# A change to a kernel

A Trainium2 kernel in raw Bass. Each change is traced through the code before it is run; then its result is given, and at the end why.

## The inputs

From the reference program:

~~~python
D_MODEL = 1024
BATCH = 1
SEQ = 256
DEPTH = 1
DEC_BATCH = 8
DEC_SEQ = 8
PAST_LEN = 2048
PAGE_SIZE = 128
DN_HEADS = 8
DN_DK = 128
DN_DV = 128
DN_CONV = 4
DN_CHUNK = 64
GM_WIDTH = 1024
GM_GROUPS = 8
GM_CHUNK = 128
N_EXPERTS = 32
TOP_K = 4
D_EXPERT = 1024
SWIGLU_LIMIT = 7.0
SWIGLU_ALPHA = 1.702
MOE_BLOCK = 128
PLE_DIM = 256
EPS = 1e-6
QK_W = DN_HEADS * DN_DK
V_W = DN_HEADS * DN_DV
QKV_W = 2 * QK_W + V_W
IN_SIZES = (QKV_W, DN_HEADS, DN_HEADS, V_W, GM_WIDTH, GM_WIDTH, D_MODEL, D_MODEL)
IN_COLS = sum(IN_SIZES)
kernel_name = 'hybrid_gdn_chunkmlp_moe_step'
~~~

The reference program's inputs, by name, type and shape:

~~~text
x_prompt: float32 [1, 256, 1024]
x_sample: float32 [8, 8, 1024]
state_delta: float32 [1, 8, 8, 128, 128]
state_conv: float32 [1, 8, 3, 3072]
p_prompt: float32 [1, 1, 256, 256]
p_sample: float32 [1, 8, 8, 256]
norm1_g: float32 [1, 1024]
w_in: float32 [1, 1024, 8208]
conv_w: float32 [1, 4, 3072]
a_log: float32 [1, 8]
dt_bias: float32 [1, 8]
dn_norm_g: float32 [1, 128]
w_proj_a: float32 [1, 1024, 1024]
gm_ln_g: float32 [1, 1024]
gm_ln_b: float32 [1, 1024]
gm_ws: float32 [1, 8, 128, 128]
gm_bs: float32 [1, 8, 128]
w_proj_b: float32 [1, 1024, 1024]
w_out: float32 [1, 1024, 1024]
norm2_g: float32 [1, 1024]
router_w: float32 [1, 1024, 32]
router_b: float32 [1, 32]
moe_w1: float32 [1, 32, 1024, 2048]
moe_b1: float32 [1, 32, 2048]
moe_w2: float32 [1, 32, 1024, 1024]
moe_b2: float32 [1, 32, 1024]
norm3_g: float32 [1, 1024]
ple_w: float32 [1, 256, 1024]
ple_gate_w: float32 [1, 1024, 1024]
final_norm_g: float32 [1024]
~~~

## The kernel

This version passes the check below. Parts that the changes do not touch are left out, as marked.

~~~python
from contextlib import ExitStack
import numpy as np
import concourse.bass as bass
from concourse import mybir
F32 = mybir.dt.float32
BF16 = mybir.dt.bfloat16
I32 = mybir.dt.int32
U32 = mybir.dt.uint32
ALU = mybir.AluOpType
ACT = mybir.ActivationFunctionType
AX = mybir.AxisListType
P = 128
D = 1024
KD = D // P
SEQ, DB, DS = 256, 8, 8
TOK = SEQ + DB * DS
TILES = ((0, 128), (128, 128), (256, 64))
# ... lines 18 to 22 left out
NE, TOPK = 32, 4
SLOTS = 64
MAXB = NE + TOK * TOPK // SLOTS
PLE = 256
EPS = 1e-6
LIMIT, ALPHA = 7.0, 1.702
# ... lines 29 to 60 left out
def hybrid_layer(nc, t):
    ctx = ExitStack()
    with ctx:
        sems = {}
        def sem(name):
            if name not in sems:
                sems[name] = ctx.enter_context(nc.semaphore(name))
            return sems[name]
        arena_words = 53000
        arena = ctx.enter_context(nc.sbuf_tensor("arena", [P, arena_words], F32))
# ... lines 71 to 89 left out
        x_at = region(3 * D)
# ... lines 91 to 97 left out
        def cst(name, rows=P, cols=None):
            at, n = CONST[name]
            return arena[0:rows, cst_at + at:cst_at + at + (n if cols is None else cols)]
        ident = cst("ident")
        slots = [view(a, KD, 512) for a in slot_at]
# ... lines 103 to 135 left out
        GR, S, S0x = [heads(big_at + i * 1024) for i in range(3)]
# ... lines 137 to 183 left out
        def moe(*dims):
            n = int(np.prod(dims))
            if mo[0] < big_at and mo[0] + n > v_at:
                mo[0] = big_at
            v = view(mo[0], *dims) if len(dims) > 1 else arena[:, mo[0]:mo[0] + n]
            mo[0] += n
            assert mo[0] <= small_at
            return v
        h2T = moe(KD, TOK)
        h2 = moe(3, D)
        rw = moe(KD, NE)
        rbias = moe(NE)
        b12 = moe(D + 2 * D)
        b12c = arena[:, v_at:v_at + 3 * D // 2].bitcast(BF16)
        b12s = arena[:, v_at + 3 * D // 2:v_at + 3 * D].bitcast(BF16)
# ... lines 199 to 204 left out
        mask = moe(3, NE)
        gmat = moe(3, NE)
        pos = moe(3, NE)
        etmp = moe(3, NE)
        chosen = moe(3 * TOPK * NE)
        chosen_g = moe(3 * TOPK * NE)
        logitT = moe(TOK)
        posT = moe(TOK)
        gmT = moe(TOK)
        cnt = moe(16)
        Eb = moe(SLOTS)
        Eb3 = moe(SLOTS // 2).bitcast(BF16)
        Eb3f = moe(SLOTS)
        posb = moe(3, SLOTS)
# ... lines 219 to 227 stand in the diff
        g_sb, u_sb, s_sb, a_sb = moe(512), moe(512), moe(512), moe(512)
        actT = moe(4, P)
        y_sb = moe(512)
        fng = view(slot_at[uslot3], D)
# ... lines 232 to 243 stand in the diff
            return ps[:, b:b + 2, :].rearrange("p a (h c) -> p (a h) c", c=P)[:, :, 0:n]
        G01, G23, G45 = (lambda n=P: pair(2, n)), (lambda n=P: pair(4, n)), (lambda n=P: pair(6, n))
        def blocks64(bank):
            return ps[:, bank, :].rearrange("p (h c) -> p h c", c=HB)
# ... lines 248 to 278 left out
        before = [len([c for c in range(NCH) if c % FRONT_SLOTS == s]) for s in range(6)]
        uslot = [(u + 2) % 6 for u in range(6)]
        class Chain:
# ... lines 282 to 286 left out
            def wait(self):
                self.eng.wait_ge(self.s, self.n)
            def link(self, ins):
                self(ins)
                self.wait()
        block = ctx.enter_context(nc.Block())
        @block.sync
        def _(sp):
            sp.dma_start(x[:, 0:2, :], t["x_prompt"][0].rearrange("(a p) d -> p a d", p=P)).then_inc(sem("x_in"), 16)
            sp.dma_start(x[0:64, 2, :], t["x_sample"].rearrange("b s d -> (b s) d")).then_inc(sem("x_in"), 16)
            sp.dma_start(arena[:, cst_at:cst_at + NCONST], t["consts"]).then_inc(sem("consts_in"), 16)
# ... lines 298 to 303 left out
            for c in range(FRONT_SLOTS):
                sp.dma_start(slots[c], chunk_src[c]).then_inc(landed[c], 16)
# ... lines 306 to 309 left out
            def chunk(c):
                sp.wait_ge(proj_done, free_at[c - FRONT_SLOTS])
                sp.dma_start(slots[c % FRONT_SLOTS], chunk_src[c]).then_inc(landed[c % FRONT_SLOTS], 16)
# ... lines 313 to 316 left out
            for h in range(H):
# ... lines 318 to 328 left out
                sp.dma_start(lng, t["gm_ln_g"].broadcast_to([P, D])).then_inc(sem("mlp_in"), 16)
                sp.dma_start(lnb, t["gm_ln_b"].broadcast_to([P, D])).then_inc(sem("mlp_in"), 16)
# ... lines 331 to 336 left out
            sp.dma_start(b12[0:NE, 0:2 * D], t["moe_b1"][0]).then_inc(sem("router_in"), 16)
            sp.dma_start(b12[0:NE, 2 * D:3 * D], t["moe_b2"][0]).then_inc(sem("router_in"), 16)
# ... lines 339 to 370 left out
            nb = sp.value_load(tab[0:1, 96 + NE - 1:96 + NE], min_val=1, max_val=MAXB)
            for c in range(2):
                sp.wait_ge(used[uslot[c]], nb)
                sp.dma_start(slots[uslot[c]], wg[:, :, c * 512:(c + 1) * 512]).then_inc(landed[uslot[c]], 16)
            sp.wait_ge(used[uslot[2]], nb)
            sp.dma_start(slots[uslot[2]].rearrange("p k n -> p (k n)")[:, 0:2048].rearrange("p (k n) -> p k n", k=2),
                         t["ple_w"][0].rearrange("(k p) n -> p k n", p=P)).then_inc(landed[uslot[2]], 16)
            sp.wait_ge(used[uslot[3]], nb)
            sp.dma_start(ptok[:, 0:2, :], t["p_prompt"][0, 0].rearrange("(a p) d -> p a d", p=P)).then_inc(sem("ple_in"), 16)
            sp.dma_start(ptok[0:64, 2, :], t["p_sample"][0].rearrange("b s d -> (b s) d")).then_inc(sem("ple_in"), 16)
            sp.dma_start(fng, t["final_norm_g"].rearrange("(a d) -> a d", a=1).broadcast_to([P, D])).then_inc(sem("ple_in"), 16)
# ... lines 382 to 388 left out
        def _(pool):
# ... lines 390 to 466 left out
            part0, part1 = b12s[0:NE, :], b12c[0:NE, :]
            link = lambda ins, n: (ins.then_inc(sem("bias_chain"), 1), pool.wait_ge(sem("bias_chain"), n))
            link(pool.tensor_copy(part0, b12[0:NE, :]), 1)
            link(pool.tensor_tensor(b12[0:NE, :], b12[0:NE, :], part0, ALU.subtract), 2)
            link(pool.tensor_copy(part1, b12[0:NE, :]), 3)
            pool.dma_start(b12s[32:64, :], part1).then_inc(sem("bias_moved"), 16)
            link(pool.tensor_tensor(b12[0:NE, :], b12[0:NE, :], part1, ALU.subtract), 4)
# ... lines 474 to 479 stand in the diff
                return pe.matmul(out, lhsT, rhs, start=first, stop=last, skip_group_check=True)
            pe.wait_ge(sem("consts_in"), 16)
            pe.wait_ge(sem("rows_loaded"), 16 * 6)
            pe.transpose(pj[1][:, 0:121], rows_in[0:121, :], ident[0:121, 0:121]).then_inc(sem("rows_turned"), 1)
            for g in range(6):
                for i in range(4):
                    f = 4 * g + i
                    m = pe.transpose(ps[:, 2 + g, 24 * i:24 * i + 24], sc_rows[0:24, f * P:(f + 1) * P], ident[0:24, 0:24])
# ... lines 488 to 504 left out
            def rows(n, c, tt, lhs, ks=range(KD)):
# ... lines 506 to 520 left out
            for n in range(FT):
                features(n, n // 4, n % 4, hT)
                m = n - 3
                if 0 <= m < 2 * H:
# ... lines 525 to 529 left out
                    mm(ps[:, 2 + m % 6, 0:TOK], cst("ones"), sq[m % 2], True, True).then_inc(sem("sumsq_done"), 1)
# ... lines 531 to 543 left out
            def fill(halves=2):
                for _ in range(halves):
                    n, part = divmod(filled[0], 2)
# ... lines 547 to 719 left out
            for i in range(8):
                features(N_YB + i, C_PB + i // 4, i % 4, uT)
            pe.wait_ge(sem("merged"), KD)
# ... lines 723 to 736 stand in the diff
                for tt, (t0, tn) in enumerate(TILES[:2]):
                    m = pe.transpose(h2T_bank(k)[:, t0:t0 + tn], h2[0:tn, tt, k * P:(k + 1) * P], ident)
                m.then_inc(sem("hT_done"), 1)
# ... lines 740 to 743 left out
            for k in range(KD):
                m = pe.transpose(ps[:, 6, 64 * k:64 * k + 64], h2[0:64, 2, k * P:(k + 1) * P], ident[0:64, 0:64])
# ... lines 746 to 749 left out
            m.then_inc(sem("logits_done"), 1)
            pe.wait_ge(sem("logitT_ready"), 1)
# ... lines 752 to 762 stand in the diff
            pe.wait_ge(sem("blocks_ready"), 1)
            mm(ps[0:NE, 4, 8:9], cst("tri", NE, NE), cnt[0:NE, 4:5], True, True).then_inc(sem("through_done"), 1)
# ... lines 765 to 773 stand in the diff
                mm(ps[0:tn, 7, SLOTS * tt:SLOTS * tt + SLOTS], posT[0:NE, t0:t0 + tn], Eb[0:NE, :], True, True)
# ... lines 775 to 829 stand in the diff
                for u in range(4, 6):
                    s = uslot[u]
                    w = slots[s].rearrange("p k n -> p (k n)").rearrange("p (k n) -> p k n", k=4)
                    pe.wait_ge(landed[s], e * 16 + 16 * (before[s] + 1))
# ... lines 834 to 867 stand in the diff
                tt = min(n // 2, 2)
                t0, tn = TILES[tt]
                for k in range(kn):
                    if tt < 2:
                        m = mm(ps[:, bank, :], lhsT[:, k, t0:t0 + tn], weights(k, n % 2), k == 0, k == kn - 1)
                    else:
                        for g in range(2):
                            m = mm(ps[64 * g:64 * g + 64, bank, :], lhsT[:, k, t0:t0 + tn], weights(k, g), k == 0, k == kn - 1)
                return m
            def turn_h3(ks):
                pe.wait_ge(sem("xn_ready"), 9)
                for k in ks:
                    if k >= 3:
                        odd = (k - 3) % 2
                        pe.wait_ge(sem(("hT_ready", "hT_odd_ready")[odd]), KD + odd + (k - 3) // 2 + 1)
                    for tt, (t0, tn) in enumerate(TILES):
# ... lines 884 to 893 stand in the diff
            pe.wait_ge(sem("hT_ready"), KD + KD // 2)
            pe.wait_ge(sem("hT_odd_ready"), KD + 1 + KD // 2)
            for half in range(2):
                pe.wait_ge(landed[uslot[half]], 16 * (before[uslot[half]] + NE + 1))
# ... lines 898 to 904 stand in the diff
            ACTF = nc.scalar.activation
            def rms(tt, squares):
                tn = TILES[tt][1]
                ch.link(ACTF(squares[0:tn], x[0:tn, tt, :], ACT.Square, accum_out=ssq[0:tn, tt:tt + 1]))
                ACTF(rstd[0:tn, tt:tt + 1], ssq[0:tn, tt:tt + 1], ACT.Sqrt, bias=eps_col[0:tn], scale=1.0 / D).then_inc(sem("rms_ready"), 1)
# ... lines 910 to 915 left out
            for k in range(0, KD, 2):
                act.wait_ge(sem("hT_done"), k + 1)
                ACTF(hT[:, k, :], pj[k % 2][:, 0:TOK], ACT.Copy, scale=g1[:, k:k + 1]).then_inc(sem("hT_ready"), 1)
            def silu_part(n):
# ... lines 920 to 922 left out
                ACTF(sg[n % 2][:, 0:CW], cv[n % 2][:, 0:CW], ACT.Sigmoid).then_inc(sem("sig_done"), 1)
            act.wait_ge(sem("pool_zeroed"), 3)
            for n in range(FT):
# ... lines 926 to 931 left out
                ACTF(zpad[n % 3][:, 3:3 + SEQ], pj[n % 2][:, 0:SEQ], ACT.Copy).then_inc(bank_free[n % 2], 1)
# ... lines 933 to 935 left out
                if 0 <= m < 2 * H:
                    act.wait_ge(sem("sumsq_done"), m + 1)
                    ACTF(rs[:, m, :], ps[:, 2 + m % 6, 0:TOK], ACT.Copy).then_inc(sem("ln_done"), 1)
# ... lines 939 to 948 left out
            def keep(halves=2):
                for _ in range(halves):
                    n, part = divmod(left[0], 2)
# ... lines 952 to 955 left out
                    if N_V <= n < N_MA:
# ... lines 957 to 961 left out
                        else:
                            for g in range(2):
                                c0 = 512 * half + 256 * g
                                m = ACTF(vtok[0:64, 2, c0:c0 + 256], pj[n % 2][64 * g:64 * g + 64, 0:256], ACT.Copy)
                        m.then_inc(bank_free[n % 2], 1)
                    else:
                        dst = gateT if n < N_U else uT if n < N_V else maT if n < N_MB else mbT
                        i = (n - N_GATE) % 8 if n < N_V else (n - N_MA) % 8
                        ACTF(dst[:, i, :], pj[n % 2][:, 0:TOK], ACT.Copy).then_inc(bank_free[n % 2], 1)
            ch(ACTF(rs, rs, ACT.Ln, bias=cst("eps")))
            keep()
            ch.wait()
            ACTF(rs[:, 0:H], rs[:, 0:H], ACT.Exp, bias=cst("qscale"), scale=-0.5).then_inc(sem("rs_ready"), 1)
# ... lines 975 to 982 left out
            for tt, (t0, tn) in enumerate(TILES):
# ... lines 984 to 999 left out
                for lev in range(LEVELS[tt]):
                    i = L0 + lev
                    if lev == 6:
# ... lines 1003 to 1006 left out
                        ACTF(Wd[64:128], blocks64(6)[64:128], ACT.Copy).then_inc(sem("W_ready"), 1)
                    elif lev:
                        act.wait_ge(sem("W_done"), i + 1)
                        ACTF(Wd[0:tn], blocks64(6)[0:tn], ACT.Copy).then_inc(sem("W_ready"), 1)
# ... lines 1011 to 1014 left out
                if tt < 2:
                    act.wait_ge(sem("r_done"), tt + 1)
                    ACTF(r[0:tn], G45()[0:tn], ACT.Copy).then_inc(sem("r_ready"), 1)
# ... lines 1018 to 1026 left out
                ACTF(W[0:tn], G01()[0:tn], ACT.Copy).then_inc(sem("u_ready"), 1)
                keep(4)
                act.wait_ge(sem("sumsq_done"), 2 * H + tt + 1)
                ACTF(rT[:, :, 0:tn], G01(tn), ACT.Ln, bias=cst("eps"), scale=1.0 / P).then_inc(sem("ln_done"), 1)
# ... lines 1031 to 1043 left out
            ACTF(sgm, gateT, ACT.Sigmoid).then_inc(sem("branch_sig_ready"), 1)
            spread_u(3)
            keep()
            ACTF(maT, maT, ACT.Sigmoid).then_inc(sem("branch_sig_ready"), 1)
# ... lines 1048 to 1053 left out
            ACTF(mbT, mbT, ACT.Sigmoid).then_inc(sem("branch_sig_ready"), 1)
# ... lines 1055 to 1057 left out
            ACTF(mrs, mvar, ACT.Sqrt, bias=cst("eps"), scale=1.0 / D).then_inc(sem("ln_std_ready"), 1)
            def turned(ks):
                for k in ks:
                    act.wait_ge(sem("hT_done"), KD + k // 2 * 2 + 2)
                    ACTF(h2T[:, k, 0:SEQ], h2T_bank(k), ACT.Copy, scale=g2[:, k:k + 1]).then_inc(sem("hT_ready"), 1)
            for tt in range(3):
# ... lines 1064 to 1066 left out
                rms(tt, h2[:, tt, :])
            turned((4, 5))
            act.wait_ge(sem("top_ready"), 1)
# ... lines 1070 to 1077 stand in the diff
                act.wait_ge(sem("glu_gate_ready"), b + 1)
# ... lines 1079 to 1094 stand in the diff
                ACTF(h3T[:, k, :], ps[:, H3_BANKS[k % 3], 0:TOK], ACT.Copy, scale=g3[:, k:k + 1]).then_inc(sem("hT_ready"), 1)
            for n in range(5):
# ... lines 1097 to 1103 stand in the diff
                    rms(tt, h2[:, tt, :])
        @block.vector
        def _(dve):
            ch = Chain(dve, sem("dve_chain"))
            TT, TS, STT = dve.tensor_tensor, dve.tensor_scalar, dve.scalar_tensor_tensor
            def over_heads(ap, rows, n):
                return ap.rearrange("p (a c) -> p a c", a=1).broadcast_to([rows, H, n])
# ... lines 1111 to 1114 left out
            def normalise(k, tt, dst):
# ... lines 1116 to 1118 left out
                TS(dst[0:tn, tt, :], x[0:tn, tt, :], rstd[0:tn, tt:tt + 1], None, ALU.mult).then_inc(sem("xn_ready"), 1)
# ... lines 1120 to 1125 left out
            for k in range(1, KD, 2):
                dve.wait_ge(sem("hT_done"), k + 1)
                TS(hT[:, k, :], pj[k % 2][:, 0:TOK], g1[:, k:k + 1], None, ALU.mult).then_inc(sem("hT_odd_ready"), 1)
# ... lines 1129 to 1139 left out
            for n in range(FT):
# ... lines 1141 to 1148 left out
                STT(a, z[:, TAPS - 1:TAPS - 1 + CW], g_conv[:, TAPS - 1, n:n + 1], a, ALU.mult, ALU.add).then_inc(sem("conv_done"), 1)
# ... lines 1150 to 1158 left out
            ch.wait()
# ... lines 1160 to 1182 left out
            TT(dcol, gce[:, :, 8:16], gce[:, :, 0:8], ALU.subtract).then_inc(sem("gce_ready"), 1)
            for tt, (t0, tn) in enumerate(TILES):
                L0 = sum(LEVELS[:tt])
                tri = cst("tri8" if tt == 2 else "tri", tn, tn)
# ... lines 1187 to 1216 left out
                for lev in range(LEVELS[tt]):
                    i = L0 + lev
                    last = lev == LEVELS[tt] - 1
                    if lev == 0:
                        dve.wait_ge(sem("Al_ready"), masks_before(tt) + 1)
                        dve.wait_ge(sem("W_done"), i + 1)
                        TT(XTd[0:tn], over_heads(cst("ident64", tn), tn, HB), Al[0][0:tn], ALU.subtract).then_inc(sem("XT_ready"), 1)
                        TT(Xd[0:tn], over_heads(cst("ident64", tn), tn, HB), blocks64(6)[0:tn], ALU.subtract).then_inc(sem("X_ready"), 1)
# ... lines 1225 to 1263 left out
                dve.nop().then_inc(sem("o_ready"), 1)
# ... lines 1265 to 1281 left out
            for h in range(H):
# ... lines 1283 to 1286 left out
                bank = [6, 4][h % 2]
                TT(S0[h % 4].rearrange("p b v -> p (b v)"), S0[h % 4].rearrange("p b v -> p (b v)"),
                   ps[:, bank:bank + 2, :].rearrange("p a c -> p (a c)"), ALU.add).then_inc(sem("S0_new"), 1)
# ... lines 1290 to 1300 left out
            for tt, (t0, tn) in enumerate(TILES):
                TS(vtok[0:tn, tt, :], vtok[0:tn, tt, :], msum[0:tn, tt:tt + 1], None, ALU.subtract).then_inc(sem("vc_ready"), 1)
            def norm_v(tt):
# ... lines 1304 to 1310 left out
                TT(vtok[0:tn, tt, :], vtok[0:tn, tt, :], lnb[0:tn], ALU.add).then_inc(sem("vnorm_ready"), 1)
# ... lines 1312 to 1318 left out
            TT(WT, G01(), over_heads(cst("tri"), P, P), ALU.mult).then_inc(sem("WT_ready"), 1)
            TT(WT8[0:64], G23(64)[0:64], over_heads(cst("tri8", 64, 64), 64, 64), ALU.mult).then_inc(sem("WT_ready"), 1)
# ... lines 1321 to 1341 left out
            for i in range(8):
# ... lines 1343 to 1351 left out
                TT(mixT[:, i, :], mixT[:, i, :], tmp, ALU.add).then_inc(sem("merged"), 1)
# ... lines 1353 to 1355 left out
            for half in range(2):
                for tt, (t0, tn) in enumerate(TILES):
                    n = N_WO + 3 * half + tt
                    dve.wait_ge(proj_done, n + 1)
                    if tt < 2:
                        xa = x[:, tt, 512 * half:512 * half + 512]
                        TT(xa, xa, pj[n % 2], ALU.add).then_inc(bank_free[n % 2], 1)
                    else:
# ... lines 1364 to 1366 left out
                        TT(xa, xa, pj[n % 2][0:64, 0:256], ALU.add).then_inc(bank_free[n % 2], 1)
                    if half and tt < 2:
                        normalise(2, tt, h2)
            def turned(ks):
                for k in ks:
                    dve.wait_ge(sem("hT_done"), KD + k // 2 * 2 + 2)
                    TS(h2T[:, k, 0:SEQ], h2T_bank(k), g2[:, k:k + 1], None, ALU.mult).then_inc(sem("hT_odd_ready"), 1)
            turned((2, 3, 6))
            normalise(2, 2, h2)
            turned((7,))
# ... lines 1377 to 1386 stand in the diff
            dve.wait_ge(sem("router_in"), 16 * 4)
            ex = cst("expert")
            dve.wait_ge(sem("logits_done"), 1)
            dve.tensor_copy(logitT[0:NE], ps[0:NE, 7, 0:TOK]).then_inc(sem("logitT_ready"), 1)
            dve.wait_ge(sem("logits_done"), 2)
            ch.wait()
            ch(TT(logit[0:64, 2, :], ps[0:64, 6, 2 * NE:3 * NE], rbias[0:64], ALU.add))
# ... lines 1394 to 1397 left out
            ch.wait()
            TT(gates[:, :, 0:TOPK], top8[:, :, 0:TOPK], top8[:, :, 0:1].broadcast_to([P, 3, TOPK]), ALU.subtract).then_inc(sem("top_ready"), 1)
            for tt in range(3):
                ch(dve.max_index(idx8[:, tt, :].bitcast(U32), top8[:, tt, :], logit[:, tt, :]))
            ch.wait()
# ... lines 1403 to 1407 left out
            dve.tensor_reduce(mask, choices(chosen).rearrange("p t k e -> p t e k"), AX.X, ALU.add).then_inc(sem("mask_ready"), 1)
            dve.wait_ge(sem("gexp_ready"), 1)
            ch.link(dve.tensor_reduce(gsum.rearrange("p (t a) -> p t a", a=1), gates[:, :, 0:TOPK], AX.X, ALU.add))
            ch.link(dve.reciprocal(gsum, gsum))
            ch.link(TT(gates[:, :, 0:TOPK], gates[:, :, 0:TOPK], gsum.rearrange("p (t a) -> p t a", a=1).broadcast_to([P, 3, TOPK]), ALU.mult))
            ch.link(TT(choices(chosen_g), choices(chosen),
                       gates[:, :, 0:TOPK].rearrange("p t (k e) -> p t k e", e=1).broadcast_to([P, 3, TOPK, NE]), ALU.mult))
            ch.link(dve.tensor_reduce(gmat, choices(chosen_g).rearrange("p t k e -> p t e k"), AX.X, ALU.add))
            dve.wait_ge(sem("mask_ready"), 1)
            dve.wait_ge(sem("rank_done"), 1)
            q = slice(0, NE)
            ch.link(dve.tensor_copy(cnt[q, 8:9], ps[q, 4, 0:1]))
            ch.link(TS(cnt[q, 0:4], cst("thr", NE), cnt[q, 8:9], None, ALU.is_lt))
            ch.link(dve.tensor_reduce(cnt[q, 9:10], cnt[q, 0:4], AX.X, ALU.add))
            TS(cnt[q, 4:5], cnt[q, 9:10], 1.0, None, ALU.add).then_inc(sem("blocks_ready"), 1)
# ... lines 1423 to 1431 stand in the diff
            ch.link(TT(cnt[q, 6:7], cnt[q, 5:6], cnt[q, 4:5], ALU.subtract))
            ch.link(TS(cnt[q, 7:8], cnt[q, 6:7], float(SLOTS), None, ALU.mult))
            ch.link(TS(Eb3f[q], cst("block", NE), cnt[q, 5:6], None, ALU.is_lt))
            ch.link(STT(Eb[q], cst("block", NE), cnt[q, 6:7], Eb3f[q], ALU.is_ge, ALU.mult))
            for i in range(3):
                m = dve.tensor_copy(Eb3[32 * i:32 * i + 32, :], Eb[q])
                ch(m)
            ch.wait()
# ... lines 1440 to 1446 stand in the diff
                ch(STT(posb[R, tt, :], cst("block", tn), -float(SLOTS), ps[R, 7, SLOTS * tt:SLOTS * tt + SLOTS], ALU.mult, ALU.add))
                ch(dve.tensor_copy(gateb[R, tt, :], ps[R, 7, 256 + SLOTS * tt:256 + SLOTS * tt + SLOTS]))
# ... lines 1449 to 1462 stand in the diff
                for tt, (t0, tn) in enumerate(TILES):
# ... lines 1464 to 1488 stand in the diff
                dve.wait_ge(sem("hT_done"), 2 * KD + 1 + k + 1)
                TS(h3T[:, k, :], ps[:, H3_BANKS[k % 3], 0:TOK], g3[:, k:k + 1], None, ALU.mult).then_inc(sem("hT_odd_ready"), 1)
            for n in range(5):
                tt = min(n // 2, 2)
                tn = TILES[tt][1]
                dve.wait_ge(sem("ple_sig_ready"), n + 1)
                dve.wait_ge(sem("ple_done"), n + 1)
                s_ = [g_sb, u_sb][n % 2]
                ch.link(TT(s_, s_, ps[:, PLE_BANKS[n], :], ALU.mult))
                if tt < 2:
                    xa = x[:, tt, 512 * (n % 2):512 * (n % 2) + 512]
                    TT(xa, xa, s_, ALU.add).then_inc(sem("ple_added"), 1)
                else:
# ... lines 1502 to 1504 left out
                    TT(xb, xb, ple_moved, ALU.add).then_inc(sem("ple_added"), 1)
# ... lines 1506 to 1531 left out
~~~

## The check

Each version is built for the chip and then run in the instruction-level simulator with its race detector on. The run must end, and the outputs must be finite and agree with the reference within bounds. A version can fail by a data race, a semaphore race, a deadlock, NaN or inf, wrong values, a read of memory that it has not written, or a refusal by the build. The simulator fills memory that was never written with NaN and refuses most reads of bytes that still belong to an earlier tile.

## Change 1, to the kernel above

~~~diff
--- before.py
+++ after.py
@@ -219,9 +219,10 @@
         gateb = moe(3, SLOTS)
         tabf = moe(160)
         tab = moe(160).bitcast(I32)
-        Psel = moe(3, SLOTS)
+        Psel1 = moe(3, SLOTS)
+        Psel = moe(3, SLOTS // 2).bitcast(BF16)
         Pg = moe(3, P)
-        PgT = moe(3 * P)
+        PgT = moe(TOK)
         xsel = moe(512)
         xselT = moe(KD, SLOTS)
         Ebc = moe(SLOTS // 2).bitcast(BF16)
@@ -232,12 +233,20 @@
         ptok = view(slot_at[uslot3] + D, 3, PLE)
         pT = moe(2, TOK)
         h3T = h2T
-        LAST_BANKS = (6, 0, 2)
-        P_BANKS = (5, 3)
-        PLE_BANKS = (4, 5, 6, 7, 2)
-        H3_BANKS = (0, 1, 3)
+        GATE_B, TURN_B, UP_B = 5, 6, 7
+        P_BANKS = (5, 6)
+        PLE_BANKS = (5, 6, 7, 0, 1)
+        H3_BANKS = (2, 3, 4)
+        GATE_BANKS = (2, 3)
+        part_words = D // 2
+        h2_parts = arena[:, x_at:x_at + 6 * part_words].bitcast(BF16).rearrange("p (t i d) -> p t i d", t=2, i=3)
+        sample_parts = [b12[:, i * part_words:(i + 1) * part_words].bitcast(BF16) for i in range(3)]
         ple_moved = y_sb[0:64]
         assert mo[0] <= small_at, (mo[0], small_at)
+        def part_of(tt, i):
+            if tt < 2:
+                return h2_parts[:, tt, i, :]
+            return sample_parts[(0, 2, 1)[i]][0:64, :]
         ps = ctx.enter_context(nc.psum_tensor("ps", [P, 8, 512], F32))
         pj = [ps[:, 0, :], ps[:, 1, :]]
         def pair(b, n=P):
@@ -474,6 +483,11 @@
             pool.wait_ge(sem("bias_moved"), 16)
             link(pool.tensor_copy(part1, b12[0:NE, :]), 5)
             pool.dma_start(b12s[64:96, :], part1).then_inc(sem("bias_moved"), 16)
+            pool.wait_ge(sem("sel_done"), 1)
+            for i in range(2):
+                for tt, (t0, tn) in enumerate(TILES):
+                    pool.wait_ge(sem("part_ready"), 3 * i + tt + 1)
+                    pool.tensor_tensor(h2[0:tn, tt, :], h2[0:tn, tt, :], part_of(tt, i)[0:tn], ALU.subtract).then_inc(sem("bias_chain"), 1)
         @block.tensor
         def _(pe):
             def mm(out, lhsT, rhs, first, last):
@@ -723,14 +737,20 @@
             for half in range(2):
                 for tt in range(3):
                     rows(N_WO + 3 * half + tt, C_WO + half, tt, mixT)
-            def select(value, tiles=(0, 1, 2)):
-                pe.wait_ge(sem("psel_ready"), value)
-                for tt in tiles:
-                    tn = TILES[tt][1]
+            def select_first():
+                pe.wait_ge(sem("psel_ready"), 1)
+                for tt, (t0, tn) in enumerate(TILES):
                     for g in range(2):
-                        m = mm(ps[64 * g:64 * g + 64, 3, :], Psel[0:tn, tt, :], h2[0:tn, tt, 512 * g:512 * g + 512], tt == 0, tt == 2)
-                if tt == 2:
-                    m.then_inc(sem("sel_done"), 1)
+                        m = mm(ps[64 * g:64 * g + 64, TURN_B, :], Psel1[0:tn, tt, :], h2[0:tn, tt, 512 * g:512 * g + 512], tt == 0, tt == 2)
+                m.then_inc(sem("sel_done"), 1)
+            def select(value):
+                pe.wait_ge(sem("psel_ready"), value * 2 - 1)
+                rows = [(Psel[:, tt, :], h2_parts[:, tt, i, :]) for tt in range(2) for i in range(3)]
+                rows += [(Psel[:, 2, :], sample_parts[0]), (Psel[0:64, 2, :], sample_parts[1][0:64, :])]
+                for i, (pick, part) in enumerate(rows):
+                    for g in range(2):
+                        m = mm(ps[64 * g:64 * g + 64, TURN_B, :], pick, part[:, 512 * g:512 * g + 512], i == 0, i == len(rows) - 1)
+                m.then_inc(sem("sel_done"), 1)
             pe.wait_ge(sem("xn_ready"), 5)
             pe.wait_ge(sem("router_in"), 16 * 4)
             for k in range(KD):
@@ -752,11 +772,14 @@
             for tt, (t0, tn) in enumerate(TILES):
                 m = pe.transpose(ps[0:tn, 6, NE * tt:NE * tt + NE], logitT[0:NE, t0:t0 + tn], ident[0:NE, 0:NE])
             m.then_inc(sem("logits_done"), 1)
+            for tt in range(2):
+                for g in range(2):
+                    mm(ps[:, 2 * tt + g, :], ident, x[:, tt, 512 * g:512 * g + 512], True, True)
             pe.wait_ge(sem("mask_ready"), 1)
             for tt, (t0, tn) in enumerate(TILES):
                 for s in range(tt + 1):
                     lhs = cst("before", tn, tn) if s == tt else cst("ones", P, tn)
-                    m = mm(ps[0:tn, 3, NE * tt:NE * tt + NE], lhs, mask[0:TILES[s][1], s, :], s == 0, s == tt)
+                    m = mm(ps[0:tn, 5, NE * tt:NE * tt + NE], lhs, mask[0:TILES[s][1], s, :], s == 0, s == tt)
             for tt, (t0, tn) in enumerate(TILES):
                 m = mm(ps[0:NE, 4, 0:1], mask[0:tn, tt, :], cst("ones", tn, 1), tt == 0, tt == 2)
             m.then_inc(sem("rank_done"), 1)
@@ -765,9 +788,9 @@
             pe.wait_ge(sem("rank_ready"), 3)
             for tt, (t0, tn) in enumerate(TILES):
                 pe.transpose(ps[0:NE, 5, t0:t0 + tn], pos[0:tn, tt, :], ident[0:tn, 0:tn])
-                m = pe.transpose(ps[0:NE, 6, t0:t0 + tn], gmat[0:tn, tt, :], ident[0:tn, 0:tn])
+                m = pe.transpose(ps[0:NE, 7, t0:t0 + tn], gmat[0:tn, tt, :], ident[0:tn, 0:tn])
             m.then_inc(sem("rankT_done"), 1)
-            select(1, (0,))
+            select_first()
             pe.wait_ge(sem("E_ready"), 1)
             pe.wait_ge(sem("rankT_ready"), 2)
             for tt, (t0, tn) in enumerate(TILES):
@@ -775,55 +798,57 @@
                 mm(ps[0:tn, 7, 256 + SLOTS * tt:256 + SLOTS * tt + SLOTS], gmT[0:NE, t0:t0 + tn], Eb[0:NE, :], True, True)
             mm(ps[0:1, 4, 128:192], cst("eid", NE), Eb[0:NE, :], True, True)
             mm(ps[0:1, 4, 192:224], cnt[0:NE, 5:6], ident[0:NE, 0:NE], True, True).then_inc(sem("perblock_done"), 1)
-            select(1, (1, 2))
             def turn_rows(value):
                 pe.wait_ge(sem("xsel_ready"), value)
                 for j in range(4):
-                    m = pe.transpose(ps[:, 5, P * j:P * j + P], xsel[:, P * j:P * j + P], ident)
+                    m = pe.transpose(ps[:, TURN_B, P * j:P * j + P], xsel[:, P * j:P * j + P], ident)
                 m.then_inc(sem("xT_done"), 1)
-            def combine(tt, y_value, free_value):
-                t0, tn = TILES[tt]
-                if tt == 0:
-                    pe.wait_ge(sem("ysb_ready"), y_value)
-                    pe.wait_ge(sem("pgT_ready"), y_value)
-                pe.wait_ge(sem("comb_free"), free_value)
+            def combine(ready):
+                pe.wait_ge(sem("ysb_ready"), ready)
+                pe.wait_ge(sem("pgT_ready"), ready)
+                for tt in range(2):
+                    for g in range(2):
+                        mm(ps[:, 2 * tt + g, :], PgT[64 * g:64 * g + 64, P * tt:P * tt + P], y_sb[64 * g:64 * g + 64, :], False, True)
                 for g in range(2):
-                    m = mm(ps[:, 6 + g, :], PgT[64 * g:64 * g + 64, t0:t0 + P], y_sb[64 * g:64 * g + 64, :], True, True)
+                    m = mm(ps[64 * g:64 * g + 64, 4, :], PgT[64 * g:64 * g + 64, 2 * P:TOK], y_sb[64 * g:64 * g + 64, :], False, True)
                 m.then_inc(sem("comb_done"), 1)
             turn_rows(1)
             pe.wait_ge(sem("tables_ready"), 1)
+            for g in range(2):
+                m = mm(ps[64 * g:64 * g + 64, 4, :], ident[0:64, 0:64], x[0:64, 2, 512 * g:512 * g + 512], True, True)
+            m.then_inc(sem("pgT_done"), 1)
             nb = pe.value_load(tab[0:1, 96 + NE - 1:96 + NE], min_val=1, max_val=MAXB)
-            pe.nop().then_inc(sem("pgT_done"), 1)
             pe.wait_ge(sem("bias_moved"), 32)
             pe.wait_ge(sem("bias_chain"), 5)
+            block_expert = pe.alloc_register("block_expert")
+            pe.reg_mov(block_expert, 0)
             with pe.Fori(0, nb) as b:
-                e = pe.value_load(tab[0:1, bass.ds(b, 1)], min_val=0, max_val=NE - 1)
-                hid_free = sem("hid_free")
-                pe.wait_ge(hid_free, b + 1)
+                e = pe.snap(block_expert, min_val=0, max_val=NE - 1)
                 pe.wait_ge(sem("xselT_ready"), b + 1)
                 for u in range(4):
                     s = uslot[u]
                     w = slots[s].rearrange("p k n -> p (k n)").rearrange("p (k n) -> p k n", k=2)
                     pe.wait_ge(landed[s], e * 16 + 16 * (before[s] + 1))
-                    for kk in range(2):
-                        k = 2 * u + kk
-                        for part in range(2):
+                    for part, bank in enumerate((GATE_B, UP_B)):
+                        if u == 0 and part == 1:
+                            pe.wait_ge(sem("ysb_ready"), b + 1)
+                        for kk in range(2):
+                            k = 2 * u + kk
                             for g in range(2):
                                 c0 = 1024 * part + 512 * g
-                                m = mm(ps[64 * g:64 * g + 64, part, :], xselT[:, k, :], w[:, kk, c0:c0 + 512], k == 0, False)
+                                m = mm(ps[64 * g:64 * g + 64, bank, :], xselT[:, k, :], w[:, kk, c0:c0 + 512], k == 0, False)
                     m.then_inc(used[s], 1)
-                    if u < 3:
-                        combine(u, b + 1, b * 3 + u + 1)
                 pe.wait_ge(sem("ebc_ready"), b + 1)
-                for part in range(2):
+                for part, bank in enumerate((GATE_B, UP_B)):
                     for g in range(2):
                         c0 = 1024 * part + 512 * g
-                        m = mm(ps[64 * g:64 * g + 64, part, :], Ebc[0:96, :], b12s[0:96, c0:c0 + 512], False, True)
+                        m = mm(ps[64 * g:64 * g + 64, bank, :], Ebc[0:96, :], b12s[0:96, c0:c0 + 512], False, True)
                 m.then_inc(sem("hid_done"), 1)
+                combine(b + 1)
                 select(b + 2)
                 pe.wait_ge(sem("act_ready"), b + 1)
                 for j in range(4):
-                    m = pe.transpose(ps[:, 4, P * j:P * j + P], a_sb[:, P * j:P * j + P], ident)
+                    m = pe.transpose(ps[:, GATE_B, P * j:P * j + P], a_sb[:, P * j:P * j + P], ident)
                 m.then_inc(sem("actT_done"), 1)
                 turn_rows(b + 2)
                 pe.wait_ge(sem("actT_ready"), b + 1)
@@ -834,34 +859,25 @@
                     for kk in range(4):
                         k = 4 * (u - 4) + kk
                         for g in range(2):
-                            m = mm(ps[64 * g:64 * g + 64, 2, :], actT[:, k % 4, 64 * (k // 4):64 * (k // 4) + 64],
+                            m = mm(ps[64 * g:64 * g + 64, UP_B, :], actT[:, k % 4, 64 * (k // 4):64 * (k // 4) + 64],
                                    w[:, kk, 512 * g:512 * g + 512], k == 0, False)
                     m.then_inc(used[s], 1)
+                pe.reg_mov(block_expert, pe.value_load(tab[0:1, bass.ds(b + 1, 1)], min_val=0, max_val=NE - 1))
                 for g in range(2):
                     c0 = 2048 + 512 * g
-                    m = mm(ps[64 * g:64 * g + 64, 2, :], Ebc[0:96, :], b12s[0:96, c0:c0 + 512], False, True)
+                    m = mm(ps[64 * g:64 * g + 64, UP_B, :], Ebc[0:96, :], b12s[0:96, c0:c0 + 512], False, True)
                 m.then_inc(sem("y_done"), 1)
+                pe.wait_ge(sem("xselT_ready"), b + 2)
                 pe.wait_ge(sem("pg_ready"), b + 1)
                 for tt, (t0, tn) in enumerate(TILES):
-                    m = pe.transpose(ps[:, 4, t0:t0 + tn], Pg[0:tn, tt, :], ident[0:tn, 0:tn])
+                    m = pe.transpose(ps[:, TURN_B, t0:t0 + tn], Pg[0:tn, tt, :], ident[0:tn, 0:tn])
                 m.then_inc(sem("pgT_done"), 1)
+            combine(nb + 1)
             pe.wait_ge(sem("ple_in"), 48)
-            pe.wait_ge(sem("xselT_ready"), nb + 1)
-            pe.wait_ge(sem("xsel_ready"), nb + 1)
             for k in range(2):
                 for tt, (t0, tn) in enumerate(TILES):
                     m = pe.transpose(ps[:, P_BANKS[k], t0:t0 + tn], ptok[0:tn, tt, k * P:(k + 1) * P], ident[0:tn, 0:tn])
             m.then_inc(sem("pT_done"), 1)
-            pe.wait_ge(sem("ysb_ready"), nb + 1)
-            pe.wait_ge(sem("pgT_ready"), nb + 1)
-            for tt, (t0, tn) in enumerate(TILES):
-                if tt < 2:
-                    pe.wait_ge(sem(("comb_free", "hid_free")[tt]), (nb * 3 + 1, nb + 1)[tt])
-                else:
-                    pe.wait_ge(sem("pT_ready"), 2)
-                for g in range(2):
-                    m = mm(ps[:, LAST_BANKS[tt] + g, :], PgT[64 * g:64 * g + 64, t0:t0 + P], y_sb[64 * g:64 * g + 64, :], True, True)
-                m.then_inc(sem("comb_done"), 1)
             pe.wait_ge(landed[uslot[2]], 16 * (before[uslot[2]] + NE + 1))
             wp = slots[uslot[2]].rearrange("p k n -> p (k n)")[:, 0:2048].rearrange("p (k n) -> p k n", k=2)
             def ple_products(n, bank, lhsT, weights, kn):
@@ -884,10 +900,11 @@
                         m = pe.transpose(ps[:, H3_BANKS[k % 3], t0:t0 + tn], h2[0:tn, tt, k * P:(k + 1) * P], ident[0:tn, 0:tn])
                     m.then_inc(sem("hT_done"), 1)
             for n in range(5):
-                if n == 2:
-                    pe.wait_ge(sem("comb_free"), nb * 3 + 2)
+                if n == 0:
+                    pe.wait_ge(sem("pT_ready"), 2)
+                elif n == 3:
+                    pe.wait_ge(sem("x_summed"), 1)
                 elif n == 4:
-                    pe.wait_ge(sem("comb_free"), nb * 3 + 4)
                     turn_h3(range(3))
                 ple_products(n, PLE_BANKS[n], pT, lambda k, g: wp[:, k, 512 * g:512 * g + 512], 2).then_inc(sem("ple_done"), 1)
             turn_h3(range(3, KD))
@@ -898,7 +915,7 @@
             for n in range(5):
                 if n >= 2:
                     pe.wait_ge(sem("ple_sig_ready"), n - 1)
-                ple_products(n, n % 2, h3T, lambda k, g: slots[uslot[g]][:, k, :], KD).then_inc(sem("ple_done"), 1)
+                ple_products(n, GATE_BANKS[n % 2], h3T, lambda k, g: slots[uslot[g]][:, k, :], KD).then_inc(sem("ple_done"), 1)
         @block.scalar
         def _(act):
             ch = Chain(act, sem("act_chain"))
@@ -1070,8 +1087,16 @@
             ACTF(gates[:, :, 0:TOPK], gates[:, :, 0:TOPK], ACT.Exp).then_inc(sem("gexp_ready"), 1)
             def rows_out(value):
                 act.wait_ge(sem("sel_done"), value)
-                ACTF(xsel, ps[:, 3, :], ACT.Copy).then_inc(sem("xsel_ready"), 1)
+                ACTF(xsel, ps[:, TURN_B, :], ACT.Copy).then_inc(sem("xsel_ready"), 1)
             rows_out(1)
+            act.wait_ge(sem("bias_chain"), 5)
+            act.wait_ge(sem("pgT_done"), 1)
+            for tt, (t0, tn) in enumerate(TILES):
+                ACTF(part_of(tt, 0), h2[0:tn, tt, :], ACT.Copy).then_inc(sem("part_ready"), 1)
+            for i in range(2):
+                for tt, (t0, tn) in enumerate(TILES):
+                    act.wait_ge(sem("bias_chain"), 5 + 3 * i + tt + 1)
+                    ACTF(part_of(tt, i + 1), h2[0:tn, tt, :], ACT.Copy).then_inc(sem("part_ready"), 1)
             act.wait_ge(sem("tables_ready"), 1)
             nb = act.value_load(tab[0:1, 96 + NE - 1:96 + NE], min_val=1, max_val=MAXB)
             with act.Fori(0, nb) as b:
@@ -1079,16 +1104,16 @@
                 ACTF(s_sb, g_sb, ACT.Sigmoid, scale=ALPHA).then_inc(sem("glu_sig_ready"), 1)
                 rows_out(b + 2)
                 act.wait_ge(sem("actT_done"), b + 1)
-                ACTF(actT.rearrange("p j c -> p (j c)"), ps[:, 4, :], ACT.Copy).then_inc(sem("actT_ready"), 1)
+                ACTF(actT.rearrange("p j c -> p (j c)"), ps[:, GATE_B, :], ACT.Copy).then_inc(sem("actT_ready"), 1)
                 act.wait_ge(sem("y_done"), b + 1)
-                ACTF(y_sb, ps[:, 2, :], ACT.Copy).then_inc(sem("ysb_ready"), 1)
+                ACTF(y_sb, ps[:, UP_B, :], ACT.Copy).then_inc(sem("ysb_ready"), 1)
                 act.wait_ge(sem("pgT_done"), b + 2)
-                ACTF(PgT[:, 0:TOK], ps[:, 4, 0:TOK], ACT.Copy).then_inc(sem("pgT_ready"), 1)
+                ACTF(PgT, ps[:, TURN_B, 0:TOK], ACT.Copy).then_inc(sem("pgT_ready"), 1)
             act.wait_ge(sem("pT_done"), 1)
             for k in range(2):
                 ACTF(pT[:, k, :], ps[:, P_BANKS[k], 0:TOK], ACT.Copy).then_inc(sem("pT_ready"), 1)
             for tt in range(3):
-                act.wait_ge(sem("comb_free"), nb * 3 + 2 + tt)
+                act.wait_ge(sem("x_summed"), tt + 1)
                 rms(tt, h2[:, tt, :])
             for k in range(0, KD, 2):
                 act.wait_ge(sem("hT_done"), 2 * KD + 1 + k + 1)
@@ -1097,7 +1122,7 @@
                 act.wait_ge(sem("ple_done"), 5 + n + 1)
                 if n >= 2:
                     act.wait_ge(sem("ple_added"), n - 1)
-                ACTF([g_sb, u_sb][n % 2], ps[:, n % 2, :], ACT.Sigmoid).then_inc(sem("ple_sig_ready"), 1)
+                ACTF([g_sb, u_sb][n % 2], ps[:, GATE_BANKS[n % 2], :], ACT.Sigmoid).then_inc(sem("ple_sig_ready"), 1)
                 if n % 2 or n == 4:
                     tt = n // 2
                     act.wait_ge(sem("ple_added"), n + 1)
@@ -1377,10 +1402,13 @@
             dve.wait_ge(sem("hT_done"), 2 * KD + 1)
             TT(h2T[:, :, SEQ:TOK], ps[:, 6, :].rearrange("p (k s) -> p k s", k=KD),
                g2.rearrange("p (k a) -> p k a", a=1).broadcast_to([P, KD, DB * DS]), ALU.mult).then_inc(sem("hT_odd_ready"), 1)
-            def pick(column):
-                for tt, (t0, tn) in enumerate(TILES):
+            def pick(column, value):
+                for tt, (t0, tn) in reversed(list(enumerate(TILES))):
                     m = TS(Psel[0:tn, tt, :], cst("slot", tn, SLOTS), column(tt, tn), None, ALU.is_equal)
-                m.then_inc(sem("psel_ready"), 1)
+                    if tt == 2:
+                        m.then_inc(sem("psel_ready"), 1)
+                dve.wait_ge(sem("psel_ready"), value)
+                dve.tensor_copy(Psel[64:128, 2, :], Psel[0:64, 2, :]).then_inc(sem("psel_ready"), 1)
             ch(dve.memset(logit[:, 2, :], 0.0))
             dve.memset(y_sb, 0.0).then_inc(sem("ysb_ready"), 1)
             dve.memset(PgT, 0.0).then_inc(sem("pgT_ready"), 1)
@@ -1423,9 +1451,11 @@
             for tt, (t0, tn) in enumerate(TILES):
                 R = slice(0, tn)
                 ch.link(TS(etmp[R, tt, :], mask[R, tt, :], -FAR, FAR, ALU.mult, ALU.add))
-                TT(pos[R, tt, :], etmp[R, tt, :], ps[R, 3, NE * tt:NE * tt + NE], ALU.add).then_inc(sem("rank_ready"), 1)
+                TT(pos[R, tt, :], etmp[R, tt, :], ps[R, 5, NE * tt:NE * tt + NE], ALU.add).then_inc(sem("rank_ready"), 1)
             dve.wait_ge(sem("rank_ready"), 3)
-            pick(lambda tt, tn: pos[0:tn, tt, 0:1])
+            for tt, (t0, tn) in enumerate(TILES):
+                m = TS(Psel1[0:tn, tt, :], cst("slot", tn, SLOTS), pos[0:tn, tt, 0:1], None, ALU.is_equal)
+            m.then_inc(sem("psel_ready"), 1)
             dve.wait_ge(sem("through_done"), 1)
             dve.wait_ge(sem("blocks_ready"), 1)
             ch.link(dve.tensor_copy(cnt[q, 5:6], ps[q, 4, 8:9]))
@@ -1440,7 +1470,7 @@
             dve.nop().then_inc(sem("E_ready"), 1)
             dve.wait_ge(sem("rankT_done"), 1)
             TS(posT[q], ps[q, 5, 0:TOK], cnt[q, 7:8], None, ALU.add).then_inc(sem("rankT_ready"), 1)
-            dve.tensor_copy(gmT[q], ps[q, 6, 0:TOK]).then_inc(sem("rankT_ready"), 1)
+            dve.tensor_copy(gmT[q], ps[q, 7, 0:TOK]).then_inc(sem("rankT_ready"), 1)
             dve.wait_ge(sem("perblock_done"), 1)
             for tt, (t0, tn) in enumerate(TILES):
                 R = slice(0, tn)
@@ -1449,14 +1479,15 @@
             ch(dve.tensor_copy(tab[0:1, 0:64], ps[0:1, 4, 128:192]))
             ch.link(dve.tensor_copy(tab[0:1, 96:128], ps[0:1, 4, 192:224]))
             dve.nop().then_inc(sem("tables_ready"), 1)
-            dve.nop().then_inc(sem("hid_free"), 1)
-            dve.nop().then_inc(sem("comb_free"), 1)
             nb = dve.value_load(tab[0:1, 96 + NE - 1:96 + NE], min_val=1, max_val=MAXB)
             def rows_turned(value):
                 dve.wait_ge(sem("xT_done"), value)
-                TT(xselT.rearrange("p (g j) s -> p g j s", g=2), ps[:, 5, :].rearrange("p (j g s) -> p g j s", j=4, g=2),
+                TT(xselT.rearrange("p (g j) s -> p g j s", g=2), ps[:, TURN_B, :].rearrange("p (j g s) -> p g j s", j=4, g=2),
                    g2.rearrange("p (g j a) -> p g j a", g=2, a=1).broadcast_to([P, 2, 4, SLOTS]), ALU.mult).then_inc(sem("xselT_ready"), 1)
             rows_turned(1)
+            dve.wait_ge(sem("part_ready"), 6)
+            ch.link(dve.tensor_copy(sample_parts[0][64:128, :], sample_parts[2][0:64, :]))
+            dve.wait_ge(sem("part_ready"), 9)
             with dve.Fori(0, nb) as b:
                 dve.wait_ge(sem("pgT_done"), b + 1)
                 dve.tensor_copy(Ebc[0:96, :], Eb3[0:96, bass.ds(b, 1)].broadcast_to([96, SLOTS])).then_inc(sem("ebc_ready"), 1)
@@ -1464,25 +1495,22 @@
                     m = TS(Pg[0:tn, tt, :], cst("slot", tn), posb[0:tn, tt, bass.ds(b, 1)], gateb[0:tn, tt, bass.ds(b, 1)], ALU.is_equal, ALU.mult)
                 m.then_inc(sem("pg_ready"), 1)
                 dve.wait_ge(sem("sel_done"), b + 1)
-                pick(lambda tt, tn: posb[0:tn, tt, bass.ds(b + 1, 1)])
-                for tt, (t0, tn) in enumerate(TILES):
-                    dve.wait_ge(sem("comb_done"), b * 3 + tt + 1)
-                    dve.wait_ge(sem("comb_free"), b * 3 + 1)
-                    TT(x[0:tn, tt, :], x[0:tn, tt, :], ps[0:tn, 6:8, :].rearrange("p a c -> p (a c)"), ALU.add).then_inc(sem("comb_free"), 1)
+                pick(lambda tt, tn: posb[0:tn, tt, bass.ds(b + 1, 1)], b * 2 + 2)
                 dve.wait_ge(sem("hid_done"), b + 1)
-                TS(g_sb, ps[:, 0, :], LIMIT, None, ALU.min).then_inc(sem("glu_gate_ready"), 1)
-                TS(u_sb, ps[:, 1, :], LIMIT, -LIMIT, ALU.min, ALU.max).then_inc(sem("hid_free"), 1)
-                dve.wait_ge(sem("hid_free"), b + 2)
+                TS(g_sb, ps[:, GATE_B, :], LIMIT, None, ALU.min).then_inc(sem("glu_gate_ready"), 1)
+                TS(u_sb, ps[:, UP_B, :], LIMIT, -LIMIT, ALU.min, ALU.max).then_inc(sem("glu_up_ready"), 1)
+                dve.wait_ge(sem("glu_up_ready"), b * 2 + 1)
                 STT(u_sb, u_sb, 1.0, g_sb, ALU.add, ALU.mult).then_inc(sem("glu_up_ready"), 1)
-                dve.wait_ge(sem("glu_up_ready"), b + 1)
+                dve.wait_ge(sem("glu_up_ready"), b * 2 + 2)
                 dve.wait_ge(sem("glu_sig_ready"), b + 1)
                 TT(a_sb, u_sb, s_sb, ALU.mult).then_inc(sem("act_ready"), 1)
                 rows_turned(b + 2)
-            for tt, (t0, tn) in enumerate(TILES):
-                dve.wait_ge(sem("comb_done"), nb * 3 + tt + 1)
-                dve.wait_ge(sem("comb_free"), nb * 3 + 1)
-                b0 = LAST_BANKS[tt]
-                TT(x[0:tn, tt, :], x[0:tn, tt, :], ps[0:tn, b0:b0 + 2, :].rearrange("p a c -> p (a c)"), ALU.add).then_inc(sem("comb_free"), 1)
+            dve.wait_ge(sem("comb_done"), nb + 1)
+            for tt in range(2):
+                dve.tensor_copy(x[:, tt, :], ps[:, 2 * tt:2 * tt + 2, :].rearrange("p a c -> p (a c)")).then_inc(sem("x_summed"), 1)
+            ch(dve.tensor_copy(x[0:64, 2, 0:512], ps[0:64, 4, :]))
+            dve.tensor_copy(x[0:64, 2, 512:1024], ps[64:128, 4, :]).then_inc(sem("x_summed"), 1)
+            ch.wait()
             for tt in range(3):
                 normalise(3, tt, h2)
             for k in range(1, KD, 2):
~~~

### Trace

1. The hunks, in order.
- Allocation: fp32 `Psel1` added, `Psel` becomes bf16, `PgT` shrinks to TOK.
- Banks: GATE_B 5, TURN_B 6, UP_B 7; new P, PLE, H3 and GATE banks; `h2_parts` over the first 6·512 words of `x_at`; `sample_parts` over `b12`; `part_of`.
- Pool: two rounds of `h2 -= part`; waits on `sel_done`, `part_ready`; increments `bias_chain`.
- PE: `select_first` (fp32) and `select` (bf16 parts) into bank 6.
- PE: identity matmuls seed x into banks 0-3; ranks move to bank 5, `gmat` transposes to bank 7.
- PE loop: `combine` accumulates into banks 0-4; the expert index lives in a register; `hid_free` and `comb_free` go.
- PE tail: `combine(nb + 1)`, waits on `pT_ready` and `x_summed`.
- ACT: nine part copies, new banks, `x_summed`.
- DVE: new `pick`, `Psel1`, a `sample_parts` copy, doubled `glu_up_ready`, x copied back from banks 0-4.

2. Are `b12`'s words free for the parts? `sample_parts` covers words 0..1535 of `b12`. The printed `moe` order places `b12` after `h2T`, `h2`, `rw` and `rbias`; `b12s` and `b12c` lie at `v_at`, which `moe` jumps over. Pool's last read of `b12` is `link(pool.tensor_copy(part1, b12[0:NE, :]), 5)`, and ACT waits `bias_chain` ≥ 5 before writing. Rows 64:128 of `sample_parts[0]` are written by the DVE copy after `part_ready` 6; `sample_parts[1]` is read on rows 0:64 only. Every read row has a writer.

3. Parts chain. ACT gives `part_ready` 1..3. Pool, i=0, waits 1, 2, 3 and brings `bias_chain` to 6, 7, 8; ACT waits 6, 7, 8 and gives 4..6. Pool, i=1, waits 4, 5, 6 and gives 9, 10, 11; ACT gives 7..9. Each semaphore has one incrementing engine, and the counts meet.

4. ACT overwrites x words 0..3071 (token tiles 0 and 1). PE read them in the seed matmuls. ACT waits `pgT_done` ≥ 1, now carried by the bank 4 seed matmul. The Trainium skill's TensorE page states that matmuls start and end in program order, so this increment covers the earlier seeds. That needs `tables_ready`, which comes from `perblock_done` and needs nothing from ACT beyond `rows_out(1)`, so no cycle forms.

5. `psel_ready`: 1 from `Psel1`; trip b adds 2b+2 (tile 2 compare) and 2b+3 (the copy). `select(b + 2)` waits 2b+3: 3 at b=0, 5 at b=1. The copy is issued after the compares of tiles 1 and 0 on DVE's in-order queue. The rewrite of `Psel` waits `sel_done` b+1. Counts agree.

6. Banks 0-4 before the loop. Banks 0-3 held projections and, through `h2T_bank`, possibly the turned `h2`; the definition of `h2T_bank` and PE's waits before the logits are left out. The seeds follow `logitT_ready`, which DVE gives after its own `turned` calls. The bank 4 seed follows `tables_ready`, a nop after a `ch.link` on the last read of bank 4. Its `start` clears the bank on all four quadrants and sets all 512 columns, so `combine` adds.

7. Bank 5 before the loop. Ranks written before `rank_done`, read by DVE up to `rank_ready` 3; PE waits for 3 before the `pos` transposes. DVE reads those for `rankT_ready`, and PE waits for 2 before the loop. Bank 7: the `gmat` transposes follow `rank_ready` 3, issued after DVE's `logitT` copy; the `posb` matmuls wait `rankT_ready` 2.

8. Bank 6 before the loop. `select_first` waits `psel_ready` 1, later than DVE's logit reads. Then `sel_done` 1, ACT copy, `xsel_ready` 1, `turn_rows(1)`, `xT_done` 1, DVE read, `xselT_ready` 1. A full chain.

9. Bank 6 in trip b. `select(b + 2)` writes it after `combine(b + 1)` waited `pgT_ready` b+1, ACT's read of the previous `Pg` transposes, and after `xselT_ready` b+1. `turn_rows(b + 2)` waits `xsel_ready` b+2. The `Pg` transposes wait the added `xselT_ready` b+2. At b=0 the values are 1, 1, 2, 2; at the last trip the tail's `combine(nb + 1)` waits `pgT_ready` nb+1 before bank 6 takes `ptok`. No gap.

10. Banks 5 and 7 in the loop. Gate matmuls of trip b+1 follow PE's `actT_ready` b+1, ACT's read of bank 5. The `a_sb` transposes wait `act_ready`, after DVE's reads of 5 and 7. Up matmuls wait `ysb_ready` b+1, ACT's read of bank 7 in trip b-1. At `hid_done` DVE reads 5 and 7 while PE writes 0-4 and 6. `y_sb` and `PgT` are rewritten after `y_done` and `pgT_done`, both later than `combine` on PE. `glu_up_ready` runs 1, 2, then 3, 4, matching 2b+1 and 2b+2.

11. The writes inside `combine`. The first loop is harmless in this respect: g=0 takes rows 0:64 into bank 2tt, g=1 rows 64:128 into bank 2tt+1, as the old code did with banks 6 and 7. The last loop is different: `mm(ps[64 * g:64 * g + 64, 4, :], PgT[64 * g:64 * g + 64, 2 * P:TOK], y_sb[64 * g:64 * g + 64, :], False, True)`. For g=0 the operands start at partition 0, tile (0, 0), output partitions 0-63 of bank 4. For g=1 they start at partition 64, tile (64, 64), output partitions 64-127 of the same bank 4. These are two row tiles writing one bank, back to back, with no semaphore between them. Can they run together? The Trainium skill's TensorE page says matmuls in distinct row groups run concurrently, a few nanoseconds apart. Its PSUM page quotes AWS that different column tiles may share a bank, but different row tiles may not access one bank at the same time and software must order them. The measured collision there is for one bank and quadrant, and these two outputs sit in different quadrants, so silicon may be lenient; the quoted rule is per bank. The paired writes of gate, up, select and the seed with `ident[0:64, 0:64]` all start their operands at partition 0 and differ in column tile only. This pair is the one case of two row tiles in one bank in this diff, first issued in trip 0 and again every trip.

12. A similar question across tt: tile 0's g=1 (bank 1, rows 64) is followed by tile 1's g=0 (bank 2, rows 0), then bank 3, then bank 4. Neighbours land in different banks; from one `combine` to the next each of banks 0-3 keeps its row tile.

13. Register and tail. `block_expert` starts at 0, block 0 being expert 0 since every expert has at least one block; `tab` index b+1 ≤ 52 lies inside the written 0:64. Tail: PLE banks 5, 6 wait `pT_ready` 2; bank 0 waits `x_summed` 1, which covers banks 0 and 1. `turn_h3` waits `xn_ready` 9, after `normalise`, issued after DVE's reads of banks 2-4. Gate banks 2, 3 follow the `hT_ready` waits. DVE's copy from `ps[64:128, 4, :]` to partitions 0:64 has one input and a 64-partition shift, like the `Eb3` copies in kind.

14. Weighing. The semaphore counts and cross-engine bank handovers close on printed lines, except where step 6 rests on lines left out, and the bf16 three-part split keeps the values. The one fault found is step 11: two row tiles writing bank 4 unordered, on every schedule from trip 0. It is expected to be reported as a PSUM bank conflict; a refusal at build is the second possibility, and a pass remains possible if the check goes by quadrant.

Verdict before the run: it fails with a data race (chance of passing: 33 in 100).

### Result

The version passed the check. It also gave the right result on a Trainium2 chip.

## Why change 1 passed

A near version failed with a data race:

~~~text
PsumBankConflict: PSUM bank conflict (core 0): DVE READ(ps) and the earlier PE WRITE(ps) both use PSUM bank 5, partitions 0-31, and nothing orders them: the earlier instruction is PE instruction #1758 and engine DVE is only synchronized with PE instructions through #1757.
Prior Instruction I-2801 :  PE Matmult wait:S[blocks_ready]>=1 out=[dt.float32@ps_set+2968:[[4096, 32], [1, 1]]] in=[dt.float32@arena_set+40402:[[53000, 32], [1, 1]], dt.float32@arena_set+24832:[[53000, 32], [1, 32]]] start_tensor_calc=True stop_tensor_calc=True tile_size=(32, 32) tile_position=(0, 0)  update:S[through_done]++1
[cut]
~~~

From that version to this one (the hunks that bear on the fault; 4 others are left out):

~~~diff
--- before.py
+++ after.py
@@ -776,6 +776,4 @@
                 for g in range(2):
                     mm(ps[:, 2 * tt + g, :], ident, x[:, tt, 512 * g:512 * g + 512], True, True)
-            for g in range(2):
-                mm(ps[64 * g:64 * g + 64, 4, :], ident[0:64, 0:64], x[0:64, 2, 512 * g:512 * g + 512], True, True)
             pe.wait_ge(sem("mask_ready"), 1)
             for tt, (t0, tn) in enumerate(TILES):
@@ -784,8 +782,8 @@
                     m = mm(ps[0:tn, 5, NE * tt:NE * tt + NE], lhs, mask[0:TILES[s][1], s, :], s == 0, s == tt)
             for tt, (t0, tn) in enumerate(TILES):
-                m = mm(ps[0:NE, 5, 400:401], mask[0:tn, tt, :], cst("ones", tn, 1), tt == 0, tt == 2)
+                m = mm(ps[0:NE, 4, 0:1], mask[0:tn, tt, :], cst("ones", tn, 1), tt == 0, tt == 2)
             m.then_inc(sem("rank_done"), 1)
             pe.wait_ge(sem("blocks_ready"), 1)
-            mm(ps[0:NE, 5, 408:409], cst("tri", NE, NE), cnt[0:NE, 4:5], True, True).then_inc(sem("through_done"), 1)
+            mm(ps[0:NE, 4, 8:9], cst("tri", NE, NE), cnt[0:NE, 4:5], True, True).then_inc(sem("through_done"), 1)
             pe.wait_ge(sem("rank_ready"), 3)
             for tt, (t0, tn) in enumerate(TILES):
@@ -817,6 +815,8 @@
             turn_rows(1)
             pe.wait_ge(sem("tables_ready"), 1)
+            for g in range(2):
+                m = mm(ps[64 * g:64 * g + 64, 4, :], ident[0:64, 0:64], x[0:64, 2, 512 * g:512 * g + 512], True, True)
+            m.then_inc(sem("pgT_done"), 1)
             nb = pe.value_load(tab[0:1, 96 + NE - 1:96 + NE], min_val=1, max_val=MAXB)
-            pe.nop().then_inc(sem("pgT_done"), 1)
             pe.wait_ge(sem("bias_moved"), 32)
             pe.wait_ge(sem("bias_chain"), 5)
@@ -1444,5 +1445,5 @@
             dve.wait_ge(sem("rank_done"), 1)
             q = slice(0, NE)
-            ch.link(dve.tensor_copy(cnt[q, 8:9], ps[q, 5, 400:401]))
+            ch.link(dve.tensor_copy(cnt[q, 8:9], ps[q, 4, 0:1]))
             ch.link(TS(cnt[q, 0:4], cst("thr", NE), cnt[q, 8:9], None, ALU.is_lt))
             ch.link(dve.tensor_reduce(cnt[q, 9:10], cnt[q, 0:4], AX.X, ALU.add))
@@ -1458,5 +1459,5 @@
             dve.wait_ge(sem("through_done"), 1)
             dve.wait_ge(sem("blocks_ready"), 1)
-            ch.link(dve.tensor_copy(cnt[q, 5:6], ps[q, 5, 408:409]))
+            ch.link(dve.tensor_copy(cnt[q, 5:6], ps[q, 4, 8:9]))
             ch.link(TT(cnt[q, 6:7], cnt[q, 5:6], cnt[q, 4:5], ALU.subtract))
             ch.link(TS(cnt[q, 7:8], cnt[q, 6:7], float(SLOTS), None, ALU.mult))
~~~

The tightest place is PSUM between routing and the loop: banks 0-3 already hold x, bank 4 must take its third tile, the ranks moved to bank 5, and the counts still need a bank. They stay in bank 4: `mm(ps[0:NE, 4, 8:9], cst("tri", NE, NE), cnt[0:NE, 4:5], True, True)` writes it while DVE reads `ps[R, 5, NE * tt:NE * tt + NE]`. The seed of bank 4 comes only after `pe.wait_ge(sem("tables_ready"), 1)`, when the `tab` copies have left it.

The near version wrote that product to `ps[0:NE, 5, 408:409]`. The message names it: I-2801 (#1758), waiting `blocks_ready`, updating `through_done`, bank 5, partitions 0-31. The message is cut before it names the DVE read, but the printed code has one read of bank 5 between `blocks_ready` and the wait on `through_done`, the rank read for `pos`: DVE had waited only `rank_done` (#1757) and waits `through_done` after it. The Trainium skill's page "PSUM — Partial Sum Buffer" gives the rule: two engines on one bank and quadrant collide even at disjoint columns.

The two bank 4 writes in `combine` come from row tiles 0 and 64 but land in quadrants 0-1 and 2-3. That page quotes AWS's rule against different row tiles per bank, yet measures the error for one bank and quadrant. The check raised nothing, and the chip run was right.

The trace in hindsight. The error began at step 11: "These are two row tiles writing one bank, back to back, with no semaphore between them." The fact is correct; step 14 then forecast "a PSUM bank conflict", assuming without support that the check goes by whole bank. The slice `ps[64 * g:64 * g + 64, 4, :]` puts g=0 in quadrants 0-1 and g=1 in quadrants 2-3, and the PSUM page's measured collision of row tiles was in a shared quadrant. Step 11 noted this and still ranked the wider quotation first.

No step paired the `through_done` write to bank 4 with DVE's rank read of bank 5; step 7 followed bank 5 only through the rank writes and the `pos` transposes. Step 4 is loose: `perblock_done` does not need `rows_out(1)`; the seed does, through `turn_rows(1)`. Step 4 also labels x words 0..3071 as token tiles 0 and 1. `region(3 * D)` is 3072 words, so `h2_parts` covers all three tiles of x, and the wait on `pgT_done` also protects the bank 4 seed's own read of `x[0:64, 2, 512 * g:512 * g + 512]`. Step 13's "b+1 ≤ 52" holds: MAXB is 52, so b is at most 51. The other counts recount correctly.

To carry over. When a change reassigns PSUM banks, list each write and read by bank and 32-partition quadrant, and check every small PE write against another engine's reads of that bank and quadrant, disjoint columns included. Treat two row tiles writing different quadrants of one bank as a doubt, not as a certain conflict.
